# A change to a kernel

A Trainium2 kernel in Tile. Each change is traced through the code before it is run; then its result is given, and at the end why.

## The inputs

From the reference program:

~~~python
D_MODEL = 4096
BATCH = 1
SEQ = 256
DEPTH = 1
GRID_W = 64
CTX_LEN = 256
D_MIX = D_MODEL
W_CONV = D_MIX // 4
W_REC = D_MIX // 4
W_ATT = D_MIX - W_CONV - W_REC
CONV_K = 31
REC_HEADS = 8
REC_BLOCK = W_REC // REC_HEADS
REC_CONV_K = 4
REC_C = 8.0
ATT_HEAD_DIM = 128
ATT_HEADS = W_ATT // ATT_HEAD_DIM
WIN_H = 8
WIN_W = 16
SPLIT_SIZES = (W_CONV, W_CONV, W_CONV, W_REC, W_REC, W_ATT, W_ATT, W_ATT, W_ATT)
N_IN = sum(SPLIT_SIZES)
EPS = 1e-6
kernel_name = "hybrid_conv_rglru_natten_prefix_dit"
_first_inputs = setup_inputs
_narrow_inputs = setup_inputs
~~~

The reference program's inputs, by name, type and shape:

~~~text
x: float32 [1, 256, 4096]
c: float32 [1, 4096]
ctx: float32 [1, 256, 4096]
c_ctx: float32 [4096]
w_ada: float32 [1, 4096, 12288]
b_ada: float32 [1, 12288]
norm_g: float32 [1, 4096]
w_in: float32 [1, 4096, 13312]
conv_w: float32 [1, 31, 1024]
conv_b: float32 [1, 1024]
ln_g: float32 [1, 1024]
ln_b: float32 [1, 1024]
w_pw: float32 [1, 1024, 1024]
b_pw: float32 [1, 1024]
rconv_w: float32 [1, 2, 4, 1024]
rconv_b: float32 [1, 2, 1024]
w_r: float32 [1, 2, 8, 128, 128]
b_r: float32 [1, 2, 1024]
w_i: float32 [1, 2, 8, 128, 128]
b_i: float32 [1, 2, 1024]
lam: float32 [1, 2, 1024]
rpb: float32 [1, 16, 15, 31]
w_out: float32 [1, 4096, 4096]
final_g: float32 [4096]
~~~

## The kernel

This version passes the check below.

~~~python
from contextlib import ExitStack
import numpy as np
import concourse.bass as bass
import concourse.tile as tile
from concourse import mybir
from concourse.masks import make_identity
from concourse._compat import with_exitstack
F32 = mybir.dt.float32
F32R = mybir.dt.float32r
AF = mybir.ActivationFunctionType
ALU = mybir.AluOpType
AX = mybir.AxisListType
PSUM = bass.MemoryType.PSUM
P = 128
D = 4096
KT = D // P
T = 256
EPS = 1e-6
SCALE = P ** -0.5
C_VAL, C_GLU, C_AG, C_RX, C_RG, C_Q, C_K, C_V, C_CG = (
    0, 1024, 2048, 3072, 4096, 5120, 7168, 9216, 11264)
BLOCKS = [1, 2, 3, 3, 3, 4, 4, 4, 4, 4]
PAIRED = 8
NPG, NRAW, NHI = 75, 3, 3
HELD = 12
HP = 200000
ADA_A, ADA_B, CAP = 2.15, 1.2, 4.0
G1, G2, G3 = 0.4, 0.3, 0.4
REC1 = (1, 2, 4, 6, 8)
ORDER = "c0 c1 a0 a1 a2 n a3".split()
@with_exitstack
def tile_hybrid_layer(ctx: ExitStack, tc: tile.TileContext, x, c, cctx_tok, c_ctx, w_ada, b_ada,
                      norm_g, w_in, conv_w, conv_b, ln_g, ln_b, w_pw, b_pw, rconv_w, rconv_b,
                      w_r, b_r, w_i, b_i, lam, rpb, w_out, final_g, masks, out):
    nc = tc.nc
    cp = ctx.enter_context(tc.tile_pool(name="cp", bufs=1))
    wp = ctx.enter_context(tc.tile_pool(name="wp", bufs=2))
    sp = ctx.enter_context(tc.tile_pool(name="sp", bufs=6))
    pg = ctx.enter_context(tc.tile_pool(name="pg", bufs=NPG))
    pp = ctx.enter_context(tc.tile_pool(name="pp", bufs=1, space=PSUM))
    uid = [0]
    off = [0]
    hp = lambda: tc.high_priority(offset=off[0])
    bg = {"q": [], "rate": lambda w: 0.0, "credit": 0.0}
    def background(weight):
        bg["credit"] = min(bg["credit"] + bg["rate"](weight), CAP)
        while bg["q"] and bg["credit"] >= 2.0:
            bg["credit"] -= 2.0
            bg["q"].pop(0)()
    def page(shape, dt=F32, name="pg"):
        uid[0] += 1
        return pg.tile(shape, dt, name=f"{name}_{uid[0]}", tag="pg", bufs=NPG)
    def bank(tag, name):
        uid[0] += 1
        return pp.tile([P, 512], F32, name=f"{name}_{uid[0]}", tag=tag, bufs=5 if tag == "g" else 3)
    def small(n, name):
        uid[0] += 1
        return sp.tile([P, n], F32, name=f"{name}_{uid[0]}", tag="small", bufs=8)
    wada = w_ada[0].rearrange("(k p) n -> p k n", p=P)
    win = w_in[0].rearrange("(k p) n -> p k n", p=P)
    wout = w_out[0].rearrange("(k p) n -> p k n", p=P)
    wpw = w_pw[0].rearrange("(k p) n -> p k n", p=P)
    V, A, S, G = nc.vector, nc.scalar, nc.sync, nc.gpsimd
    ident = cp.tile([P, P], F32, name="ident")
    make_identity(nc, ident)
    cols = cp.tile([P, 5, P], F32, name="cols")
    where = {}
    q128 = lambda v: v.rearrange("(r q) -> r q", q=P)
    cw_rows = conv_w[0].rearrange("k (t q) -> (k t) q", q=P)
    groups = [
        [("c", q128(c[0])), ("c_ctx", q128(c_ctx)), ("norm_g", q128(norm_g[0]))],
        [("b_ada", q128(b_ada[0])), ("ln_g", q128(ln_g[0])), ("b_pw", q128(b_pw[0])),
         ("rcb", rconv_b[0].rearrange("d (t q) -> (d t) q", q=P))],
        [("cw0", cw_rows[0:128])],
        [("cw1", cw_rows[128:248]), ("conv_b", q128(conv_b[0]))],
        [("ln_b", q128(ln_b[0])), ("rcw", rconv_w[0].rearrange("d j (t q) -> (d j t) q", q=P)),
         ("lam", lam[0].rearrange("d (t q) -> (d t) q", q=P)),
         ("b_i", b_i[0].rearrange("d (t q) -> (d t) q", q=P)),
         ("b_r", b_r[0].rearrange("d (t q) -> (d t) q", q=P))],
    ]
    def load_group(gi):
        t = page([P, P], name="rows")
        r = 0
        for name, ap in groups[gi]:
            n = ap.shape[0]
            A.dma_start(t[r:r + n], ap)
            where[name] = (gi, r)
            r += n
        ps = bank("aux", "psc")
        nc.tensor.transpose(ps[:, :r], t[:r], ident[:r, :r])
        V.tensor_copy(cols[:, gi, :r], ps[:, :r])
    def col(name, i, n=1):
        gi, r = where[name]
        return cols[:, gi, r + i:r + i + n]
    load_group(0)
    load_group(1)
    warm = cp.tile([P, 1], F32, name="warm")
    A.activation(warm, ident[:, 0:1], AF.Exp)
    scol = cp.tile([P, 64], F32, name="scol")
    cc64 = cols[:, 0, 0:64]
    V.tensor_scalar(scol, cc64, -80.0, None, ALU.max)
    A.activation(scol, scol, AF.Exp, scale=-1.0)
    V.tensor_scalar(scol, scol, 1.0, None, ALU.add)
    V.reciprocal(scol, scol)
    V.tensor_mul(scol, scol, cc64)
    cpad = [page([P, 16, 32], name="cpad") for _ in range(2)]
    for i in range(2):
        G.memset(cpad[i], 0.0)
        for s in range(2):
            V.tensor_copy(cpad[i][:, :, s:s + 1],
                          scol[:, 32 * s + 16 * i:32 * s + 16 * i + 16].rearrange("p (k o) -> p k o", o=1))
    sel = cp.tile([P, 2], F32, name="sel")
    for s in range(2):
        V.reduce_sum(sel[:, s:s + 1], ident[:, s:P:32], axis=AX.X)
    mask = cp.tile([P, 2, 64], F32, name="mask")
    A.dma_start(mask, masks)
    ones = cp.tile([P, 1], F32, name="ones")
    G.memset(ones, 1.0)
    tiny = cp.tile([P, 1], F32, name="tiny")
    G.memset(tiny, 1e-30)
    modG = cp.tile([P, KT, 2], F32, name="modG")
    modS = cp.tile([P, KT, 2], F32, name="modS")
    gcol = cp.tile([P, KT], F32, name="gcol")
    adas = [page([P, 512], name="adas") for _ in range(2)]
    junk = page([P, 512], name="junk")
    for t in adas + [junk]:
        G.memset(t, 0.0)
    gacc = [cp.tile([P, 512], F32, name=f"gacc{i}") for i in range(2)]
    def accumulate(k, w, n, which):
        for b in which:
            a, s = gacc[b][:, :n], scol[:, 32 * b + k:32 * b + k + 1]
            if k == 0:
                V.tensor_scalar(a, w, s, None, ALU.mult)
            else:
                V.scalar_tensor_tensor(a, w, s, a, ALU.mult, ALU.add)
    def ada_units(k0, s, parts=(0, 1), on_vector=False):
        def fin_(part, st):
            srcs = gacc
            if st is not None:
                srcs = [adas[part]]
                V.tensor_copy(adas[part][:, :s * P], st["ps"][:, :s * P])
            sums = small(8, "sums").rearrange("p (k o) -> p k o", o=2)
            for b, src in enumerate(srcs):
                pm = bank("aux", "psm")
                for i in range(s):
                    nc.tensor.transpose(pm[:, i * P:(i + 1) * P], src[:, i * P:(i + 1) * P], ident)
                if st is None:
                    V.reduce_sum(sums[:, :s, b:b + 1], pm[:, :s * P].rearrange("p (k n) -> p k n", n=P), axis=AX.X)
                else:
                    V.reduce_sum(sums[:, :s], pm[:, :s * P].rearrange("p (k q o) -> p k o q", q=4, o=32)[:, :, 0:2],
                                 axis=AX.X)
            dst = (modG if part == 0 else modS)[:, k0:k0 + s, :]
            ba = col("b_ada", (KT if part == 0 else 0) + k0, s)[:, :, None].to_broadcast([P, s, 2])
            V.tensor_add(dst, sums[:, :s], ba)
            if part == 0:
                V.scalar_tensor_tensor(dst, dst, 1.0, col("norm_g", k0, s)[:, :, None].to_broadcast([P, s, 2]),
                                       ALU.add, ALU.mult)
        units = []
        for part in parts:
            c0 = (D if part == 0 else 0) + k0 * P
            st = {}
            if on_vector:
                def unit(kg, c0=c0):
                    raw = wp.tile([P, 4, 512], F32, name="raw", tag="raw", bufs=NRAW)
                    S.dma_start(raw[:, :, :s * P], wada[:, kg:kg + 4, c0:c0 + s * P])
                    with hp():
                        for j in range(4):
                            accumulate(kg + j, raw[:, j, :s * P], s * P, (0, 1))
                def fin(part=part):
                    with hp():
                        fin_(part, None)
                units += [lambda kg=kg, u=unit: u(kg) for kg in range(0, KT, 4)] + [fin]
                continue
            W = s * P
            kk = 16 // s // 4 * 4
            def unit(kg, W=W, kk=kk, c0=c0, st=st):
                if "ps" not in st:
                    st["ps"] = bank("aux", "psa")
                raw = wp.tile([P, kk, W], F32, name="raw", tag="raw", bufs=NRAW)
                S.dma_start(raw, wada[:, kg:kg + kk, c0:c0 + W])
                with hp():
                    for j in range(kk):
                        k = kg + j
                        q = k % 4
                        nc.tensor.matmul(st["ps"][32 * q:32 * q + 32, :W], cpad[k // 16][:, k % 16, :], raw[:, j, :],
                                         start=(k < 4), stop=(k >= KT - 4))
            units += [lambda kg=kg, u=unit: u(kg) for kg in range(0, KT, kk)]
            def fin(part=part, st=st):
                with hp():
                    fin_(part, st)
            units.append(fin)
        return units
    gated = set()
    def g_units():
        units = []
        for oc in range(8):
            st = {}
            def unit(kg, oc=oc, st=st):
                raw = wp.tile([P, 4, 512], F32, name="raw", tag="raw", bufs=NRAW)
                S.dma_start(raw, wada[:, kg:kg + 4, 2 * D + 512 * oc:2 * D + 512 * oc + 512])
                st["a"] = gacc[oc % 2]
                with hp():
                    for j in range(4):
                        s = scol[:, kg + j:kg + j + 1]
                        if kg + j == 0:
                            V.tensor_scalar(st["a"], raw[:, j], s, None, ALU.mult)
                        else:
                            V.scalar_tensor_tensor(st["a"], raw[:, j], s, st["a"], ALU.mult, ALU.add)
            def fin(oc=oc, st=st):
                pm = bank("aux", "psg")
                for j in range(4):
                    nc.tensor.matmul(pm[:, j:j + 1], st["a"][:, j * P:(j + 1) * P], ones, start=True, stop=True)
                V.tensor_add(gcol[:, 4 * oc:4 * oc + 4], pm[:, 0:4], col("b_ada", 2 * KT + 4 * oc, 4))
                gated.add(oc)
            units += [lambda kg=kg, u=unit: u(kg) for kg in range(0, KT, 4)]
            units.append(fin)
        return units
    def rsqrt(y, v, t):
        A.activation(y, v, AF.Sqrt)
        V.reciprocal(y, y)
        V.tensor_mul(t, y, y)
        V.tensor_mul(t, t, v)
        V.tensor_scalar(t, t, -0.5, 1.5, ALU.mult, ALU.add)
        V.tensor_mul(y, y, t)
    ss = cp.tile([P, 4, 8], F32, name="ss")
    X = {}
    toks = [cctx_tok[0, 0:P], cctx_tok[0, P:2 * P], x[0, 0:P], x[0, P:2 * P]]
    xp = {}
    def load_x(cc):
        for tt in range(4):
            xp[tt, cc] = page([P, 512], name="xp")
            S.dma_start(xp[tt, cc], toks[tt][:, cc * 512:(cc + 1) * 512])
    for cc in range(8):
        load_x(cc)
    for cc in range(8):
        if cc < 2:
            *us, fin = ada_units(0, BLOCKS[0], parts=(cc,))
            for u in us:
                u()
            if cc == 0:
                fin()
        for tt in range(4):
            A.activation(junk, xp[tt, cc], AF.Square, accum_out=ss[:, tt, cc:cc + 1])
        pst = []
        for j in range(4):
            ps = bank("g", "pst")
            for tt in range(4):
                nc.tensor.transpose(ps[:, tt * P:(tt + 1) * P], xp[tt, cc][:, j * P:(j + 1) * P], ident)
            pst.append(ps)
        for j in range(4):
            X[cc * 4 + j] = xp[j, cc]
            V.tensor_copy(xp[j, cc], pst[j])
    off[0] = HP
    with hp():
        rst = cp.tile([P, 4], F32, name="rst")
        V.reduce_sum(rst, ss, axis=AX.X)
        ms, mt = small(4, "ms"), small(4, "mt")
        V.tensor_scalar(ms, rst, 1.0 / D, EPS, ALU.mult, ALU.add)
        rsqrt(rst, ms, mt)
        psr = bank("aux", "psR")
        for tt in range(4):
            nc.tensor.transpose(psr[:, tt * P:(tt + 1) * P], rst[:, tt:tt + 1].to_broadcast([P, P]), ident)
        R = page([P, 512], name="R")
        V.tensor_copy(R, psr)
    fin()
    CH, LH = {}, {}
    def make_h(k):
        h = page([P, 512], name="h")
        CH[k] = page([P, 2, T], F32R, name="ch")
        LH[k] = page([P, 2, T], F32R, name="lh")
        for s, dst in ((1, CH[k]), (0, LH[k])):
            sl = slice(0, T) if s == 1 else slice(T, 2 * T)
            V.scalar_tensor_tensor(h[:, sl], X[k][:, sl], modG[:, k, s:s + 1], R[:, sl], ALU.mult, ALU.mult)
            A.activation(dst[:, 0], h[:, sl], AF.Identity, bias=modS[:, k, s:s + 1])
            V.scalar_tensor_tensor(dst[:, 1], h[:, sl], modS[:, k, s:s + 1], dst[:, 0].bitcast(F32),
                                   ALU.add, ALU.subtract)
        del X[k]
    def weights(view, ks, c0):
        for i in range(0, len(ks), 4):
            kp = ks[i:i + 4]
            raw = wp.tile([P, 4, 512], F32, name="raw", tag="raw", bufs=NRAW)
            S.dma_start(raw[:, :len(kp)], view[:, kp[0]:kp[0] + len(kp), c0:c0 + 512])
            for o in range(0, len(kp), 2):
                n = min(2, len(kp) - o)
                hi = wp.tile([P, 2, 512], F32R, name="hi", tag="hi", bufs=NHI)
                lo = wp.tile([P, 2, 512], F32R, name="lo", tag="lo", bufs=NHI)
                with hp():
                    A.copy(hi[:, :n], raw[:, o:o + n])
                    V.tensor_sub(lo[:, :n], raw[:, o:o + n], hi[:, :n].bitcast(F32))
                yield kp[o:o + n], hi, lo
    def gemm_cm(view, ks, c0, movs):
        nb = 2 * len(movs)
        banks = [bank("g", "gcm") for _ in range(nb)]
        for kp, wh, wl in weights(view, ks, c0):
            for nt in range(4):
                for j, k in enumerate(kp):
                    last = k == ks[-1]
                    seq = [(wh, m, 0) for m in range(len(movs))] + [(wh, m, 1) for m in range(len(movs))] + \
                          [(wl, m, 0) for m in range(len(movs))]
                    for qi, (w, m, part) in enumerate(seq):
                        r = nt * len(movs) + m
                        first = k == ks[0] and qi < len(movs) and r % 2 == 0
                        nc.tensor.matmul(banks[r // 2][:, (r % 2) * T:(r % 2) * T + T],
                                         w[:, j, nt * P:(nt + 1) * P], movs[m][k][:, part],
                                         start=first, stop=last and qi >= 2 * len(movs), skip_group_check=True)
            background(len(movs))
        return banks
    def gemm_tm(view, ks, c0, stats, end=True):
        banks = [bank("g", "gtm") for _ in stats]
        for kp, wh, wl in weights(view, ks, c0):
            for b, (src, t0) in enumerate(stats):
                for j, k in enumerate(kp):
                    hh, hl = src[k][:, 0, t0:t0 + P], src[k][:, 1, t0:t0 + P]
                    first = k == ks[0]
                    last = end and k == ks[-1]
                    nc.tensor.matmul(banks[b], hh, wh[:, j], start=first, stop=False)
                    nc.tensor.matmul(banks[b], hh, wl[:, j], start=False, stop=False)
                    nc.tensor.matmul(banks[b], hl, wh[:, j], start=False, stop=last)
            background(len(stats) / 2)
        return banks
    hbi = cp.tile([P, 16], F32, name="hbi")
    hbr = cp.tile([P, 16], F32, name="hbr")
    nbr = cp.tile([P, 16], F32, name="nbr")
    p4 = cp.tile([P, 16], F32, name="p4")
    n4 = cp.tile([P, 16], F32, name="n4")
    hlb = cp.tile([P, 8], F32, name="hlb")
    hpw = cp.tile([P, 8], F32, name="hpw")
    def columns():
        V.tensor_scalar(hbi, col("b_i", 0, 16), 0.5, None, ALU.mult)
        V.tensor_scalar(hbr, col("b_r", 0, 16), 0.5, None, ALU.mult)
        V.tensor_scalar(nbr, col("b_r", 0, 16), -1.0, None, ALU.mult)
        V.tensor_scalar(hlb, col("ln_b", 0, 8), 0.5, None, ALU.mult)
        V.tensor_scalar(hpw, col("b_pw", 0, 8), 0.5, None, ALU.mult)
        lm = col("lam", 0, 16)
        sA, sB, sC, sD = (small(16, "sfp") for _ in range(4))
        V.tensor_scalar(sA, lm, -1.0, None, ALU.mult)
        V.tensor_tensor(sA, sA, lm, ALU.min)
        A.activation(sA, sA, AF.Exp)
        V.tensor_scalar(sB, sA, 2.0, None, ALU.add)
        V.reciprocal(sB, sB)
        V.tensor_mul(sB, sA, sB)
        V.tensor_mul(sC, sB, sB)
        V.tensor_scalar(sD, sC, 1.0 / 19, 1.0 / 17, ALU.mult, ALU.add)
        for n in (15, 13, 11, 9, 7, 5, 3, 1):
            V.tensor_mul(sD, sD, sC)
            V.tensor_scalar(sD, sD, 1.0 / n, None, ALU.add)
        V.tensor_mul(sD, sD, sB)
        V.tensor_scalar(sD, sD, 2.0, None, ALU.mult)
        V.tensor_scalar(sA, lm, -1.0, 0.0, ALU.mult, ALU.max)
        V.tensor_add(sD, sD, sA)
        V.tensor_scalar(p4, sD, 4.0, None, ALU.mult)
        V.tensor_scalar(n4, sD, -4.0, None, ALU.mult)
    rec = []
    def ybs(n):
        return acc[("r", n // 4), n % 4 // 2 * 2][:, (n % 2) * T:(n % 2) * T + T]
    def recurrence(n):
        if not rec:
            rec.extend([page([P, 512], name="rec") for _ in range(3)] for _ in range(2))
            rec.extend(page([P, 2, 2, P], name="gw") for _ in range(2))
        Xr = acc[("r", n // 4), n % 4]
        x3 = Xr.rearrange("p (s t) -> p s t", s=2)
        gw = rec[2 + n % 2]
        for d in range(2):
            G.dma_start(gw[:, d, 0], w_r[0, d, n])
            G.dma_start(gw[:, d, 1], w_i[0, d, n])
        cis = (n, 8 + n)
        for d in range(2):
            xc = rec[d][0]
            tap = lambda j: col("rcw", (d * 4 + j) * 8 + n)
            xc3 = xc.rearrange("p (s t) -> p s t", s=2)
            V.tensor_scalar(xc, Xr, tap(3 if d == 0 else 0), col("rcb", cis[d]), ALU.mult, ALU.add)
            for s in (1, 2, 3):
                if d == 0:
                    o, i_, w = xc3[:, :, s:], x3[:, :, :T - s], tap(3 - s)
                else:
                    o, i_, w = xc3[:, :, :T - s], x3[:, :, s:], tap(s)
                V.scalar_tensor_tensor(o, i_, w, o, ALU.mult, ALU.add)
        prs = []
        for d in range(2):
            xc, e, ti = rec[d]
            ci = cis[d]
            pr = bank("aux", "pr")
            nc.tensor.matmul(pr, gw[:, d, 0], xc, start=True, stop=True)
            pi = bank("aux", "pi")
            nc.tensor.matmul(pi, gw[:, d, 1], xc, start=True, stop=True)
            A.activation(ti, pi, AF.Tanh, bias=hbi[:, ci:ci + 1], scale=0.5)
            A.activation(e, pr, AF.Relu, bias=nbr[:, ci:ci + 1], scale=-1.0)
            A.activation(pr, pr, AF.Tanh, bias=hbr[:, ci:ci + 1], scale=0.5)
            prs.append(pr)
        for d in range(2):
            xc, e, ti = rec[d]
            A.activation(e, e, AF.Exp, scale=-1.0)
            A.activation(prs[d], prs[d], AF.Abs)
            V.scalar_tensor_tensor(ti, ti, 1.0, xc, ALU.add, ALU.mult)
            V.scalar_tensor_tensor(e, prs[d], 1.0, e, ALU.add, ALU.mult)
        for d in range(2):
            xc, e, ti = rec[d]
            ci = cis[d]
            A.activation(xc, e, AF.Exp, scale=n4[:, ci:ci + 1])
            A.activation(e, e, AF.Tanh, scale=p4[:, ci:ci + 1])
            A.activation(prs[d], xc, AF.Square)
        for d in range(2):
            e = rec[d][1]
            V.scalar_tensor_tensor(e, prs[d], 1.0, e, ALU.add, ALU.mult)
        for d in range(2):
            e = rec[d][1]
            A.activation(e, e, AF.Sqrt, bias=tiny)
        for d in range(2):
            a, e, ti = rec[d]
            V.scalar_tensor_tensor(ti, e, 0.5, ti, ALU.mult, ALU.mult)
            if d == 0:
                V.tensor_tensor_scan(e, a, ti, 0.0, ALU.mult, ALU.add)
            else:
                for s, init in ((0, 0.0), (1, e[:, 0:1])):
                    sl = slice(s * T, s * T + T)
                    V.tensor_tensor_scan(e[:, sl][:, ::-1], a[:, sl][:, ::-1], ti[:, sl][:, ::-1], init,
                                         ALU.mult, ALU.add)
        V.tensor_add(ybs(n), rec[0][1][:, T:], rec[1][1][:, T:])
    acc = {}
    side = [lambda n=n: recurrence(n) for n in range(8)]
    def aside(n=1):
        for _ in range(n):
            if side:
                side.pop(0)()
    def spill(banks, key):
        for i, b in enumerate(banks):
            with hp():
                if (key, i) not in acc:
                    acc[key, i] = page([P, 512], name="acc")
                    A.copy(acc[key, i], b)
                else:
                    V.tensor_add(acc[key, i], acc[key, i], b)
    starts = [sum(BLOCKS[:i]) for i in range(len(BLOCKS))]
    done = set()
    aq = []
    bi = 1
    while bi < len(BLOCKS):
        if bi < PAIRED:
            aq += ada_units(starts[bi], BLOCKS[bi])
        else:
            pe = ada_units(starts[bi], BLOCKS[bi]) + [lambda bi=bi: done.add(bi)]
            bi += 1
            pe += ada_units(starts[bi], BLOCKS[bi], parts=(0,))
            ve = ada_units(starts[bi], BLOCKS[bi], parts=(1,), on_vector=True)
            for i, u in enumerate(pe):
                aq.append(u)
                n = len(ve) * (i + 1) // len(pe) - len(ve) * i // len(pe)
                aq += ve[len(ve) * i // len(pe):][:n]
        aq.append(lambda bi=bi: done.add(bi))
        bi += 1
    gq = g_units()
    bg["q"] = aq + gq
    bg["rate"] = lambda w: ADA_A * w - ADA_B if len(done) + 1 < len(BLOCKS) else G1 * w
    with hp():
        for k in range(BLOCKS[0]):
            make_h(k)
    chunks = [("r", 0), ("k", 0), ("v", 0), ("k", 1), ("v", 1), ("k", 2), ("v", 2), ("k", 3), ("r", 1), ("v", 3)]
    for bi, s in enumerate(BLOCKS):
        k0 = starts[bi]
        ks = list(range(k0, k0 + s))
        more = bi + 1 < len(BLOCKS)
        if not more:
            chunks = sorted(chunks, key=lambda u: u[0] != "r")
        for ci, (kind, i) in enumerate(chunks):
            if kind == "r":
                bk = gemm_cm(win, ks, C_RX + 512 * i, [CH, LH])
            elif kind == "k":
                bk = gemm_cm(win, ks, C_K + 512 * i, [CH])
            else:
                bk = gemm_tm(win, ks, C_V + 512 * i, [(CH, 0), (CH, P), (LH, 0), (LH, P)])
            spill(bk, (kind, i))
            if ci == 8 and more:
                while bi + 1 not in done:
                    bg["q"].pop(0)()
                with hp():
                    for k in range(k0 + s, k0 + s + BLOCKS[bi + 1]):
                        make_h(k)
            if bi == 1 and ci < 3:
                load_group(2 + ci)
            if bi == 2 and ci == 0:
                columns()
            if not more and ci in REC1:
                aside()
    def cw(tap, t):
        r = tap * 8 + t
        return col("cw0", r) if r < 128 else col("cw1", r - 128)
    ALLK = list(range(KT))
    MIX = {}
    def split_mix(k, src):
        MIX[k] = page([P, 2, T], F32R, name="mix")
        A.copy(MIX[k][:, 0], src)
        V.tensor_sub(MIX[k][:, 1], src, MIX[k][:, 0].bitcast(F32))
    def silu2(b):
        t = page([P, 512], name="sil")
        with hp():
            A.activation(t, b, AF.Tanh, scale=0.5)
            V.scalar_tensor_tensor(t, t, 1.0, b, ALU.add, ALU.mult)
        return t
    atts = []
    def attention(h, q, kl, cg):
        i = h % 4
        kc = acc[("k", h // 4), i // 2][:, (i % 2) * T:(i % 2) * T + T]
        if h in (0, 4):
            atts.append([page([P, 6, 64], name="B"), page([P, 512], name="pr"), page([P, 512], name="pr")])
        B3, *Ps = atts[h % len(atts)]
        for rl in range(2):
            G.dma_start(B3[64 * rl:64 * rl + 64],
                        bass.AP(tensor=rpb.tensor, offset=rpb.offset + h * 465 + (5 - rl) * 31 - 48,
                                ap=[[1, 64], [31, 6], [1, 64]]))
        G.tensor_mul(B3, B3, mask[:, 0:1].to_broadcast([P, 6, 64]))
        G.tensor_add(B3, B3, mask[:, 1:2].to_broadcast([P, 6, 64]))
        B = B3.rearrange("p a b -> p (a b)")
        for qt in range(2):
            ps = bank("aux", "sc")
            qq = q[:, qt * P:(qt + 1) * P]
            nc.tensor.matmul(ps[:, :T], qq, kc, start=True, stop=True)
            nc.tensor.matmul(ps[:, T:], qq, kl, start=True, stop=True)
            off = P * (1 - qt)
            V.tensor_add(ps[:, T:], ps[:, T:], B[:, off:off + T])
            nm, sm = small(1, "nm"), small(1, "sm")
            V.reduce_max(nm, ps, axis=AX.X, negate=True)
            A.activation(Ps[qt], ps, AF.Exp, bias=nm, accum_out=sm)
            V.reciprocal(sm, sm)
            V.tensor_scalar(Ps[qt], Ps[qt], sm, None, ALU.mult)
        pt = []
        for kp in range(2):
            ps = bank("aux", "pt")
            for kt in range(2):
                for qt in range(2):
                    nc.tensor.transpose(ps[:, kt * T + qt * P:kt * T + qt * P + P],
                                        Ps[qt][:, (2 * kp + kt) * P:(2 * kp + kt + 1) * P], ident)
            pt.append(ps)
        for kp in range(2):
            A.copy(Ps[kp], pt[kp])
        ps = bank("aux", "y")
        for kt in range(4):
            nc.tensor.matmul(ps[:, :T], acc[("v", h // 4), kt][:, i * P:(i + 1) * P],
                             Ps[kt // 2][:, (kt % 2) * T:(kt % 2) * T + T], start=(kt == 0), stop=(kt == 3))
        cg4 = cg.rearrange("p (r c) -> p r c", c=64)
        V.scalar_tensor_tensor(cg4, cg4, 0.5, ps[:, :T].rearrange("p (r c) -> p r c", c=64)[:, :, ::-1],
                               ALU.mult, ALU.mult)
        split_mix(16 + h, cg)
    def att_group(g):
        kl, q, cg = [], [], []
        for b in gemm_cm(win, ALLK, C_K + 512 * g, [LH]):
            t = page([P, 2, T], name="kl")
            with hp():
                A.copy(t.rearrange("p a b -> p (a b)"), b)
            kl += [t[:, 0], t[:, 1]]
        aside()
        for b in gemm_cm(win, ALLK, C_Q + 512 * g, [LH]):
            t = page([P, 2, T], name="q")
            with hp():
                A.mul(t.rearrange("p a (r c) -> p (a r) c", c=64)[:, :, ::-1],
                      b.rearrange("p (r c) -> p r c", c=64), SCALE)
            q += [t[:, 0], t[:, 1]]
        aside()
        for b in gemm_cm(win, ALLK, C_CG + 512 * g, [LH]):
            t = silu2(b).rearrange("p (a b) -> p a b", a=2)
            cg += [t[:, 0], t[:, 1]]
        aside()
        for i in range(4):
            attention(4 * g + i, q[i], kl[i], cg[i])
    upad, cv = {}, {}
    def conv_in(g):
        vals = []
        for b in gemm_cm(win, ALLK, C_VAL + 512 * g, [LH]):
            t = page([P, 512], name="val")
            with hp():
                A.mul(t, b, 0.5)
            vals.append(t)
        aside()
        for bi, b in enumerate(gemm_cm(win, ALLK, C_GLU + 512 * g, [LH])):
            t = page([P, 512], name="glu")
            with hp():
                A.activation(t, b, AF.Tanh, scale=0.5)
            for j in range(2):
                n = 4 * g + 2 * bi + j
                upad[n] = page([P, T + 30], name="upad")
                G.memset(upad[n][:, 0:15], 0.0)
                G.memset(upad[n][:, T + 15:T + 30], 0.0)
                V.scalar_tensor_tensor(upad[n][:, 15:T + 15], t[:, j * T:j * T + T], 1.0,
                                       vals[bi][:, j * T:j * T + T], ALU.add, ALU.mult)
        aside()
    def conv(n):
        if n % 2 == 0:
            cv[n // 2] = page([P, 2, T], name="cv")
        o = cv[n // 2][:, n % 2]
        V.tensor_scalar(o, upad[n][:, 0:T], cw(0, n), col("conv_b", n), ALU.mult, ALU.add)
        for tap in range(1, 31):
            V.scalar_tensor_tensor(o, upad[n][:, tap:tap + T], cw(tap, n), o, ALU.mult, ALU.add)
    SH = {}
    def conv_ln():
        om = page([P, P], name="om")
        G.memset(om, 1.0 / 1024)
        pm = bank("aux", "mu")
        for n in range(8):
            nc.tensor.matmul(pm[:, :T], om, cv[n // 2][:, n % 2], start=(n == 0), stop=(n == 7))
        t1, t2 = page([P, 2, T], name="lnt"), page([P, 2, T], name="lnt")
        mu, rs, var, tv = t1[:, 0], t1[:, 1], t2[:, 0], t2[:, 1]
        A.copy(mu, pm[:, :T])
        for m in range(4):
            V.tensor_sub(cv[m], cv[m], mu[:, None, :].to_broadcast([P, 2, T]))
        pv = bank("aux", "var")
        sq = page([P, 2, T], name="sq")
        for n in range(8):
            A.activation(sq[:, n % 2], cv[n // 2][:, n % 2], AF.Square)
            nc.tensor.matmul(pv[:, :T], om, sq[:, n % 2], start=(n == 0), stop=(n == 7))
        V.tensor_scalar(var, pv[:, :T], EPS, None, ALU.add)
        rsqrt(rs, var, tv)
        for n in range(8):
            o = cv[n // 2][:, n % 2]
            th = sq[:, n % 2]
            V.scalar_tensor_tensor(o, o, col("ln_g", n), rs, ALU.mult, ALU.mult)
            A.activation(th, o, AF.Tanh, bias=hlb[:, n:n + 1], scale=0.5)
            V.tensor_scalar(o, o, col("ln_b", n), None, ALU.add)
            V.scalar_tensor_tensor(o, th, 1.0, o, ALU.add, ALU.mult)
            SH[n] = page([P, 2, T], F32R, name="sh")
            A.copy(SH[n][:, 0], o)
            V.tensor_sub(SH[n][:, 1], o, SH[n][:, 0].bitcast(F32))
    bg["rate"] = lambda w: G2 * w
    for step in ORDER:
        if step[0] == "a":
            att_group(int(step[1]))
        elif step[0] == "c":
            conv_in(int(step[1]))
            side += [lambda n=n: conv(n) for n in range(4 * int(step[1]), 4 * int(step[1]) + 4)]
        elif step[0] == "n":
            aside(16)
            conv_ln()
        else:
            aside(int(step[1]))
    for g in range(2):
        for bi, b in enumerate(gemm_cm(win, ALLK, C_RG + 512 * g, [LH])):
            t = silu2(b)
            for j in range(2):
                n = 4 * g + 2 * bi + j
                yb = ybs(n)
                V.scalar_tensor_tensor(yb, t[:, j * T:j * T + T], 0.5, yb, ALU.mult, ALU.mult)
                split_mix(8 + n, yb)
    PW = []
    for g in range(2):
        for bi, b in enumerate(gemm_cm(wpw, list(range(8)), 512 * g, [SH])):
            t = page([P, 512], name="pw")
            for j in range(2):
                n = 4 * g + 2 * bi + j
                with hp():
                    V.tensor_scalar(t[:, j * T:j * T + T], b[:, j * T:j * T + T], 0.25, hpw[:, n:n + 1],
                                    ALU.mult, ALU.add)
            PW.append(t)
    for g in range(2):
        for bi, b in enumerate(gemm_cm(win, ALLK, C_AG + 512 * g, [LH])):
            t = silu2(b)
            pw = PW[2 * g + bi]
            V.tensor_mul(pw, pw, t)
            for j in range(2):
                split_mix(4 * g + 2 * bi + j, pw[:, j * T:j * T + T])
    korder = list(range(16, 32)) + list(range(8, 16)) + list(range(8))
    bg["rate"] = lambda w: G3 * w
    s2 = cp.tile([P, 2, 8], F32, name="s2")
    Y = {}
    for oc in range(8):
        c0 = oc * 512
        xr = []
        for tt in range(2):
            t = page([P, 512], name="xr")
            G.dma_start(t, x[0, tt * P:(tt + 1) * P, c0:c0 + 512])
            xr.append(t)
        fg = page([P, 512], name="fg")
        G.dma_start(fg, final_g[c0:c0 + 512][None, :].to_broadcast([P, 512]))
        gl = page([P, 512], name="gl")
        def gate():
            while oc not in gated:
                bg["q"].pop(0)()
            pgl = bank("aux", "pgl")
            for j in range(4):
                nc.tensor.transpose(pgl[:, j * P:(j + 1) * P],
                                    gcol[:, 4 * oc + j:4 * oc + j + 1].to_broadcast([P, P]), ident)
            A.copy(gl, pgl)
        def row(tt, b):
            y = Y[tt, oc] = page([P, 512], name="y")
            with hp():
                V.tensor_mul(y, b, gl)
                V.tensor_add(y, y, xr[tt])
                A.activation(xr[tt], y, AF.Square, accum_out=s2[:, tt, oc:oc + 1])
            V.tensor_mul(y, y, fg)
        if oc < 7:
            bk = gemm_tm(wout, korder, c0, [(MIX, 0), (MIX, P)])
            gate()
            for tt in range(2):
                row(tt, bk[tt])
            continue
        gate()
        bk = gemm_tm(wout, korder[:-HELD], c0, [(MIX, 0), (MIX, P)], end=False)
        held = []
        for i in range(KT - HELD, KT, 2):
            kp = korder[i:i + 2]
            raw = wp.tile([P, 4, 512], F32, name="raw", tag="raw", bufs=NRAW)
            S.dma_start(raw[:, 0:2], wout[:, kp[0]:kp[0] + 2, c0:c0 + 512])
            for j, k in enumerate(kp):
                hi, lo = page([P, 512], F32R, name="hh"), page([P, 512], F32R, name="hl")
                with hp():
                    A.copy(hi, raw[:, j])
                    V.tensor_sub(lo, raw[:, j], hi.bitcast(F32))
                held.append((k, hi, lo))
        for tt in range(2):
            for k, hi, lo in held:
                m = MIX[k][:, :, tt * P:(tt + 1) * P]
                nc.tensor.matmul(bk[tt], m[:, 0], hi, start=False, stop=False)
                nc.tensor.matmul(bk[tt], m[:, 0], lo, start=False, stop=False)
                nc.tensor.matmul(bk[tt], m[:, 1], hi, start=False, stop=k == korder[-1])
            row(tt, bk[tt])
            with hp():
                rf, ms, mt = small(1, "rf"), small(1, "ms"), small(1, "mt")
                V.reduce_sum(rf, s2[:, tt], axis=AX.X)
                V.tensor_scalar(ms, rf, 1.0 / D, EPS, ALU.mult, ALU.add)
                rsqrt(rf, ms, mt)
            for o in range(8):
                y = Y[tt, o]
                if o % 3 == 2:
                    A.mul(y, y, rf)
                else:
                    V.tensor_scalar(y, y, rf, None, ALU.mult)
                S.dma_start(out[0, tt * P:(tt + 1) * P, o * 512:(o + 1) * 512], y)
_INS = ["x", "c", "ctx", "c_ctx", "w_ada", "b_ada", "norm_g", "w_in", "conv_w", "conv_b", "ln_g", "ln_b",
        "w_pw", "b_pw", "rconv_w", "rconv_b", "w_r", "b_r", "w_i", "b_i", "lam", "rpb", "w_out", "final_g"]
def _window():
    qc = 63 - np.arange(P) % 64
    start = np.clip(qc - 8, 0, 48)
    kc = np.arange(64)
    inside = (kc[None, :] >= start[:, None]) & (kc[None, :] < start[:, None] + 16)
    return np.stack([inside, np.where(inside, 0.0, -1e30)], axis=1).astype(np.float32)
def kernel(**inputs):
    import concourse.bacc as _bacc
    from concourse.bass_utils import run_bass_kernel_spmd as _run
    nc = _bacc.Bacc("TRN2", target_bir_lowering=False, num_devices=1)
    arrays, args = {}, []
    def add(name, a):
        a = np.ascontiguousarray(a)
        arrays[name] = a
        args.append(nc.dram_tensor(name, a.shape, mybir.dt.from_np(a.dtype), kind="ExternalInput").ap())
    order = ["x", "c", "ctx", "c_ctx"] + _INS[4:]
    for name in order:
        add(f"in_{name}_dram", inputs[name])
    add("in_masks_dram", _window())
    args.append(nc.dram_tensor("out_0_dram", (1, T, D), F32, kind="ExternalOutput").ap())
    with tile.TileContext(nc, schedule_with_timeline_sim=True) as tc:
        tile_hybrid_layer(tc, *args)
    r = _run(nc, [arrays], core_ids=[0])
    return r.results[0]["out_0_dram"]
~~~

## The check

Each version is built for the chip and then run in the instruction-level simulator with its race detector on. The run must end, and the outputs must be finite and agree with the reference within bounds. A version can fail by a data race, a semaphore race, a deadlock, NaN or inf, wrong values, a read of memory that it has not written, or a refusal by the build. The simulator fills memory that was never written with NaN and refuses most reads of bytes that still belong to an earlier tile. Tile gives a tile its slot at its first write; tiles of one tag take their slots in the order in which the code first writes them, while other ready work may be reordered; a deadlock over slots is found when the kernel is built. The race detector takes semaphore waits and drains, with what follows from them, as order. Queue order serves between TensorE's matmuls and transposes, except in the row-tile case below; on another engine it does not order a compute instruction's write after an earlier compute instruction's read, whatever the distance. It also counts as data races, when nothing orders them, two engines on one PSUM bank and 32-partition quadrant, reads included; two matmuls from different row tiles of one tiling mode into one bank and quadrant; and two Pool instructions in which different Q7 cores both read or both write the same 16 partitions, the cores being counted from each operand's start partition. A wait on an engine's compute instruction covers its earlier compute instructions. Most reads of SBUF or PSUM bytes last written under another tensor's name are refused, padding included.

## Change 1, to the kernel above

~~~diff
--- before.py
+++ after.py
@@ -21,7 +21,7 @@
     0, 1024, 2048, 3072, 4096, 5120, 7168, 9216, 11264)
 BLOCKS = [1, 2, 3, 3, 3, 4, 4, 4, 4, 4]
 PAIRED = 8
-NPG, NRAW, NHI = 75, 3, 3
+NPG, NRAW, NHI, NH4 = 69, 3, 3, 6
 HELD = 12
 HP = 200000
 ADA_A, ADA_B, CAP = 2.15, 1.2, 4.0
@@ -50,6 +50,9 @@
     def page(shape, dt=F32, name="pg"):
         uid[0] += 1
         return pg.tile(shape, dt, name=f"{name}_{uid[0]}", tag="pg", bufs=NPG)
+    def wide(shape, dt=F32, name="wide"):
+        uid[0] += 1
+        return pg.tile(shape, dt, name=f"{name}_{uid[0]}", tag="wide", bufs=NH4)
     def bank(tag, name):
         uid[0] += 1
         return pp.tile([P, 512], F32, name=f"{name}_{uid[0]}", tag=tag, bufs=5 if tag == "g" else 3)
@@ -263,18 +266,21 @@
         R = page([P, 512], name="R")
         V.tensor_copy(R, psr)
     fin()
-    CH, LH = {}, {}
+    H4, CH, LH = {}, {}, {}
     def make_h(k):
-        h = page([P, 512], name="h")
-        CH[k] = page([P, 2, T], F32R, name="ch")
+        h = X[k]
+        H4[k] = wide([P, 2, 2, T], F32R, name="h4")
+        CH[k] = H4[k][:, :, 0]
+        for s in (1, 0):
+            sl = slice(0, T) if s == 1 else slice(T, 2 * T)
+            hi, lo = H4[k][:, 0, 1 - s], H4[k][:, 1, 1 - s]
+            V.scalar_tensor_tensor(h[:, sl], h[:, sl], modG[:, k, s:s + 1], R[:, sl], ALU.mult, ALU.mult)
+            A.activation(hi, h[:, sl], AF.Identity, bias=modS[:, k, s:s + 1])
+            V.scalar_tensor_tensor(lo, h[:, sl], modS[:, k, s:s + 1], hi.bitcast(F32), ALU.add, ALU.subtract)
+        del X[k]
+    def keep_h(k):
         LH[k] = page([P, 2, T], F32R, name="lh")
-        for s, dst in ((1, CH[k]), (0, LH[k])):
-            sl = slice(0, T) if s == 1 else slice(T, 2 * T)
-            V.scalar_tensor_tensor(h[:, sl], X[k][:, sl], modG[:, k, s:s + 1], R[:, sl], ALU.mult, ALU.mult)
-            A.activation(dst[:, 0], h[:, sl], AF.Identity, bias=modS[:, k, s:s + 1])
-            V.scalar_tensor_tensor(dst[:, 1], h[:, sl], modS[:, k, s:s + 1], dst[:, 0].bitcast(F32),
-                                   ALU.add, ALU.subtract)
-        del X[k]
+        A.copy(LH[k], H4[k][:, :, 1].bitcast(F32))
     def weights(view, ks, c0):
         for i in range(0, len(ks), 4):
             kp = ks[i:i + 4]
@@ -304,6 +310,17 @@
                                          w[:, j, nt * P:(nt + 1) * P], movs[m][k][:, part],
                                          start=first, stop=last and qi >= 2 * len(movs), skip_group_check=True)
             background(len(movs))
+        return banks
+    def gemm_both(view, ks, c0):
+        banks = [bank("g", "gcb") for _ in range(4)]
+        for kp, wh, wl in weights(view, ks, c0):
+            for nt in range(4):
+                for j, k in enumerate(kp):
+                    sl = slice(nt * P, (nt + 1) * P)
+                    nc.tensor.matmul(banks[nt], wh[:, j, sl], H4[k][:, 0], start=k == ks[0], stop=False)
+                    nc.tensor.matmul(banks[nt], wh[:, j, sl], H4[k][:, 1], start=False, stop=False)
+                    nc.tensor.matmul(banks[nt], wl[:, j, sl], H4[k][:, 0], start=False, stop=k == ks[-1])
+            background(2)
         return banks
     def gemm_tm(view, ks, c0, stats, end=True):
         banks = [bank("g", "gtm") for _ in stats]
@@ -355,8 +372,10 @@
         return acc[("r", n // 4), n % 4 // 2 * 2][:, (n % 2) * T:(n % 2) * T + T]
     def recurrence(n):
         if not rec:
-            rec.extend([page([P, 512], name="rec") for _ in range(3)] for _ in range(2))
-            rec.extend(page([P, 2, 2, P], name="gw") for _ in range(2))
+            t = [wide([P, 2, 512], name="rec") for _ in range(3)]
+            rec.extend([t[d][:, 0], t[d][:, 1], t[2][:, d]] for d in range(2))
+            gws = wide([P, 2, 2, 2, P], name="gw")
+            rec.extend(gws[:, i] for i in range(2))
         Xr = acc[("r", n // 4), n % 4]
         x3 = Xr.rearrange("p (s t) -> p s t", s=2)
         gw = rec[2 + n % 2]
@@ -462,12 +481,10 @@
         if not more:
             chunks = sorted(chunks, key=lambda u: u[0] != "r")
         for ci, (kind, i) in enumerate(chunks):
-            if kind == "r":
-                bk = gemm_cm(win, ks, C_RX + 512 * i, [CH, LH])
-            elif kind == "k":
-                bk = gemm_cm(win, ks, C_K + 512 * i, [CH])
+            if kind == "v":
+                bk = gemm_tm(win, ks, C_V + 512 * i, [(CH, 0), (CH, P)])
             else:
-                bk = gemm_tm(win, ks, C_V + 512 * i, [(CH, 0), (CH, P), (LH, 0), (LH, P)])
+                bk = gemm_both(win, ks, (C_RX if kind == "r" else C_K) + 512 * i)
             spill(bk, (kind, i))
             if ci == 8 and more:
                 while bi + 1 not in done:
@@ -475,6 +492,9 @@
                 with hp():
                     for k in range(k0 + s, k0 + s + BLOCKS[bi + 1]):
                         make_h(k)
+            if ci == 4:
+                for k in ks:
+                    keep_h(k)
             if bi == 1 and ci < 3:
                 load_group(2 + ci)
             if bi == 2 and ci == 0:
@@ -497,11 +517,11 @@
             V.scalar_tensor_tensor(t, t, 1.0, b, ALU.add, ALU.mult)
         return t
     atts = []
-    def attention(h, q, kl, cg):
+    def attention(h, q, vl, cg):
         i = h % 4
-        kc = acc[("k", h // 4), i // 2][:, (i % 2) * T:(i % 2) * T + T]
         if h in (0, 4):
-            atts.append([page([P, 6, 64], name="B"), page([P, 512], name="pr"), page([P, 512], name="pr")])
+            prs = wide([P, 2, 512], name="pr")
+            atts.append([page([P, 6, 64], name="B"), prs[:, 0], prs[:, 1]])
         B3, *Ps = atts[h % len(atts)]
         for rl in range(2):
             G.dma_start(B3[64 * rl:64 * rl + 64],
@@ -513,8 +533,7 @@
         for qt in range(2):
             ps = bank("aux", "sc")
             qq = q[:, qt * P:(qt + 1) * P]
-            nc.tensor.matmul(ps[:, :T], qq, kc, start=True, stop=True)
-            nc.tensor.matmul(ps[:, T:], qq, kl, start=True, stop=True)
+            nc.tensor.matmul(ps, qq, acc[("k", h // 4), i], start=True, stop=True)
             off = P * (1 - qt)
             V.tensor_add(ps[:, T:], ps[:, T:], B[:, off:off + T])
             nm, sm = small(1, "nm"), small(1, "sm")
@@ -534,19 +553,20 @@
             A.copy(Ps[kp], pt[kp])
         ps = bank("aux", "y")
         for kt in range(4):
-            nc.tensor.matmul(ps[:, :T], acc[("v", h // 4), kt][:, i * P:(i + 1) * P],
+            v = acc[("v", h // 4), kt] if kt < 2 else vl[kt - 2]
+            nc.tensor.matmul(ps[:, :T], v[:, i * P:(i + 1) * P],
                              Ps[kt // 2][:, (kt % 2) * T:(kt % 2) * T + T], start=(kt == 0), stop=(kt == 3))
         cg4 = cg.rearrange("p (r c) -> p r c", c=64)
         V.scalar_tensor_tensor(cg4, cg4, 0.5, ps[:, :T].rearrange("p (r c) -> p r c", c=64)[:, :, ::-1],
                                ALU.mult, ALU.mult)
         split_mix(16 + h, cg)
     def att_group(g):
-        kl, q, cg = [], [], []
-        for b in gemm_cm(win, ALLK, C_K + 512 * g, [LH]):
-            t = page([P, 2, T], name="kl")
+        vl, q, cg = [], [], []
+        for b in gemm_tm(win, ALLK, C_V + 512 * g, [(LH, 0), (LH, P)]):
+            t = page([P, 512], name="vl")
             with hp():
-                A.copy(t.rearrange("p a b -> p (a b)"), b)
-            kl += [t[:, 0], t[:, 1]]
+                A.copy(t, b)
+            vl.append(t)
         aside()
         for b in gemm_cm(win, ALLK, C_Q + 512 * g, [LH]):
             t = page([P, 2, T], name="q")
@@ -560,7 +580,7 @@
             cg += [t[:, 0], t[:, 1]]
         aside()
         for i in range(4):
-            attention(4 * g + i, q[i], kl[i], cg[i])
+            attention(4 * g + i, q[i], vl, cg[i])
     upad, cv = {}, {}
     def conv_in(g):
         vals = []
@@ -733,7 +753,7 @@
 def kernel(**inputs):
     import concourse.bacc as _bacc
     from concourse.bass_utils import run_bass_kernel_spmd as _run
-    nc = _bacc.Bacc("TRN2", target_bir_lowering=False, num_devices=1)
+    nc = _bacc.Bacc("TRN2", target_bir_lowering=False, num_devices=1, dynamic_dma_scratch_size=4096)
     arrays, args = {}, []
     def add(name, a):
         a = np.ascontiguousarray(a)
~~~

### Trace

1. The hunks in order.
 - Constants: `NPG` 75 to 69, new `NH4` = 6.
 - `wide`: new tag of 6 slots in pool `pg`.
 - `make_h`: works in place on `X[k]`, one `H4` tile [P,2,2,T] per k, `CH[k]` a view of it. `keep_h` copies the latent half to an `LH` page.
 - `gemm_both`: four "g" banks, moving operand of 512 columns.
 - `recurrence`: scratch moves from pages to four wide tiles.
 - Block loop: k chunks give 4 banks, v chunks 2; `keep_h` at `ci == 4`.
 - `attention`: `prs` is a wide tile, one 512-column score matmul, latent v from `vl`.
 - `att_group`: computes latent V instead of latent K.
 - `Bacc`: `dynamic_dma_scratch_size=4096`.

2. Space. A wide tile is 2·2·256·4 = 4096 B, so 6 take 24,576 B. Pages shrink by 6·2048 = 12,288 B, for net growth of 12,288 B per partition. The Trainium skill's SBUF page puts the DMA-descriptor scratch at 16 KiB; read as bytes per partition, 4096 returns 16,384 − 4,096 = 12,288 B. The growth is cancelled exactly.

3. Is the smaller scratch enough for the Pool DMAs? The largest run count is the `B3` load: 64 partitions × 6 rows = 384 runs. The skill puts each ring on 16 partitions with 16 B descriptors, so even half of 4096 B on 16 partitions holds 2048. Nothing in the printed lines reaches that.

4. Layout. With s = 1, `1 - s` = 0, so context is column half 0 and latent half 1. `CH[k] = H4[k][:, :, 0]` indexes as [part, T], as `gemm_tm` expects. `H4[k][:, 0]` is 512 contiguous columns, context then latent, which is the old order of `acc[("r", ..)]`. One bank holds 512 fp32, and `start=k == ks[0]` with `stop=False` falls only on the first matmul into each bank; the later ones accumulate. The output is written as [P,512] against [P,2,T]; the counts agree.

5. Values. `acc[("k", g), i]` is now context|latent for head i, so `ps[:, :T]` and `ps[:, T:]` keep their meaning. `vl[kt - 2]` gives the two latent token tiles in the old order. `keep_h` re-rounds already rounded parts, which leaves them unchanged. `hi` is written by ACT before `lo` reads it.

6. Wide slots in the blocks. For blocks of 4, the current block holds 4 and the next wants 4, while 6 exist. `make_h` runs after chunk 8; the third and fourth `hi` writes wait until chunk 9 has read the old tiles. Does chunk 9 need anything of theirs? It needs raw, hi, lo and g banks, and its `acc` pages exist by then. No cycle forms.

7. Wide slots in the last block: 4 `H4` tiles, then in first-write order `gws`, t[0], t[1], t[2]. The first two fit; t[1] waits for chunk 9. Meanwhile pr and pi of d = 0 may hold two aux banks, and a gate `fin` behind them waits. Could that stop the weights through `raw`? Chunks 2 to 9 add 4·2·0.8 + 4·2·0.4 = 9.6 credit, about 5 units. One column group is 9 units, so at most one `fin` stalls, and units after it use the other `gacc`. The weights keep flowing. After the blocks, rec (4) plus two `prs` make 6.

8. Pages in the blocks. Accumulators: r 2·4 = 8, k 4·4 = 16, v 4·2 = 8, total 32. At `ci == 4` of any block X plus LH is 32. With cpad 2, adas 2 and R 1 the sum is 32 + 32 + 5 = 69, exactly `NPG`. The rows pages of block 1 come before its `keep_h`, with 67 held. It fits.

9. Pages after the blocks, the old version first as a check on the counting. REC1 runs recurrences 0 to 4; `conv_in(0)` runs 5 between val and glu, then 6 at its end. Accumulators r0[1], r0[3], r1[1] are dead by upad 3, leaving LH 32 + acc 29 + rec 8 = 69. Add 4 upads, vals[1] and the second glu: 75, the old `NPG` exactly.

10. One old count seems to exceed 75. At `MIX[16]`: 60 + 4 upads + 2 cv + 6 (kl, q, cg) + 3 = 75, and MIX is the 76th. Head 1's scores, however, need no new page, and they release the first q, kl and k pages. So later work may free slots, provided it needs no new page itself.

11. Now the new version in `conv_in(0)`: LH 32 + acc 29 + 4 upads + 2 = 67 of 69. Fits.

12. `conv_in(1)`: two val pages, then `aside()` is recurrence 7, after which r keeps only the tiles `ybs` uses: r0[0], r0[2], r1[0], r1[2]. Base = LH 32 + k 16 + v 8 + r 4 = 60. The recurrence scratch no longer returns pages here, being wide.
 - upads 0 to 3 and two vals: 66.
 - first glu 67, upad 4 68, upad 5 69. Its multiply runs; vals[0] and glu 0 go: 67.
 - second glu 68, upad 6 69.
 - upad 7: `G.memset(upad[n][:, 0:15], 0.0)` is its first write and needs a 70th slot.

13. Can anything free a slot first? vals[1] and the second glu are last read by `V.scalar_tensor_tensor(upad[n][:, 15:T + 15], ...)` for j = 1, which writes upad 7 itself. upads 0 to 3 are read by `conv(0)` to `conv(3)`; conv(0) is popped by the `aside()` after the glu loop and first writes `cv[0]`, a page later in order than upad 7, and the others are later still. `cw` and the columns live in `cp`.

14. The other holders: LH pages are read to the end by the gate GEMMs. The k and v pages are released by attention, which needs `vl`, `q` and `cg` pages, all later in tag order. The r pages wait for `silu2` pages. Gate units touch raw, gacc and aux, no pages. The escape of step 10 is missing here, and the wait closes on itself.

15. Weighing. Layout, banks, wide slots and space hold on the printed lines; the unprinted shape check of the 3-D moving operand is a small risk. The page demand of 70 against 69 in `conv_in(1)` follows from program order on every schedule, and the same counting gives exactly 75 for the passing code. The forecast is a slot deadlock, found while the kernel is built, at the eighth upad.

Verdict before the run: it deadlocks (chance of passing: 8 in 100).

### Result

The version deadlocked.

~~~text
DeadlockException: Deadlock detected!
Tile upad_625_9052 (needed by I-9053, InstMemset from kernel.py::600) is waiting for a slot of tag 'pg' of pool 'pg' (bufs=69); all of that tag's slots are held by acc_100_622, acc_101_624, acc_104_640, acc_105_642, acc_112_684, acc_113_686, acc_114_688, acc_115_690, acc_118_706, acc_119_708, acc_126_755, acc_127_757, acc_128_759, acc_129_761, acc_132_777, acc_133_779, acc_138_823, acc_139_825, acc_140_827, acc_141_829, acc_148_860, acc_150_864, acc_157_903, acc_158_905, acc_90_568, acc_92_572, acc_98_618, acc_99_620, glu_623_9046, lh_120_710, lh_181_1115, lh_182_1117, lh_231_1712, lh_232_1714 [cut]
Tile raw_10163 (needed by I-10164, InstDMACopy from kernel.py::203) is waiting for a slot of tag 'raw' (without tag= or offset=, a tile's tag is its name) of pool 'wp' (bufs=3); all of that tag's slots are held by raw_10047, raw_10105, raw_9989.
Tile hi_10019 (needed by I-10021, InstTensorCopy from kernel.py::294) is waiting for a slot of tag 'hi' (without tag= or offset=, a tile's tag is its name) of pool 'wp' (bufs=3); all of that tag's slots are held by hi_9927, hi_9955, hi_9991.
Tile gcm_638_9924 (needed by I-9943, InstMatmult from kernel.py::309) is waiting for a slot of tag 'g' of pool 'pp' (bufs=5); all of that tag's slots are held by gcm_631_9409, gcm_632_9410, gcm_637_9923, gtm_627_9088, gtm_628_9089.
If the tiles on a line above must be live at the same time, raise bufs= for their tag or give some of them another tag.
  line 767, in kernel: with tile.TileContext(nc, schedule_with_timeline_sim=True) as tc:
~~~

## Trying a fix

Step 12 found it: `upad_625`, its memset at line 600, wants a 70th page while all 69 are held, `glu_623` among them (the holder list is cut). A repair must also cover `att_group(0)`, whose `vl` and `q` pages come before `conv(2)` can take `cv[1]`.

~~~diff
--- before.py
+++ after.py
@@ -563,16 +563,16 @@
     def att_group(g):
         vl, q, cg = [], [], []
-        for b in gemm_tm(win, ALLK, C_V + 512 * g, [(LH, 0), (LH, P)]):
-            t = page([P, 512], name="vl")
+        vt = wide([P, 2, 512], name="vl")
+        for bi, b in enumerate(gemm_tm(win, ALLK, C_V + 512 * g, [(LH, 0), (LH, P)])):
             with hp():
-                A.copy(t, b)
-            vl.append(t)
+                A.copy(vt[:, bi], b)
+            vl.append(vt[:, bi])
         aside()
-        for b in gemm_cm(win, ALLK, C_Q + 512 * g, [LH]):
-            t = page([P, 2, T], name="q")
+        qw = wide([P, 2, 512], name="q")
+        for bi, b in enumerate(gemm_cm(win, ALLK, C_Q + 512 * g, [LH])):
             with hp():
-                A.mul(t.rearrange("p a (r c) -> p (a r) c", c=64)[:, :, ::-1],
+                A.mul(qw[:, bi].rearrange("p (r c) -> p r c", c=64)[:, :, ::-1],
                       b.rearrange("p (r c) -> p r c", c=64), SCALE)
-            q += [t[:, 0], t[:, 1]]
+            q += [qw[:, bi, 0:T], qw[:, bi, T:2 * T]]
         aside()
         for b in gemm_cm(win, ALLK, C_CG + 512 * g, [LH]):
@@ -584,10 +584,8 @@
     upad, cv = {}, {}
     def conv_in(g):
-        vals = []
-        for b in gemm_cm(win, ALLK, C_VAL + 512 * g, [LH]):
-            t = page([P, 512], name="val")
+        vals = wide([P, 2, 512], name="val")
+        for bi, b in enumerate(gemm_cm(win, ALLK, C_VAL + 512 * g, [LH])):
             with hp():
-                A.mul(t, b, 0.5)
-            vals.append(t)
+                A.mul(vals[:, bi], b, 0.5)
         aside()
         for bi, b in enumerate(gemm_cm(win, ALLK, C_GLU + 512 * g, [LH])):
@@ -601,5 +599,5 @@
                 G.memset(upad[n][:, T + 15:T + 30], 0.0)
                 V.scalar_tensor_tensor(upad[n][:, 15:T + 15], t[:, j * T:j * T + T], 1.0,
-                                       vals[bi][:, j * T:j * T + T], ALU.add, ALU.mult)
+                                       vals[:, bi, j * T:j * T + T], ALU.add, ALU.mult)
         aside()
     def conv(n):
~~~

With `vals` wide, `upad` 7 is page 60 + 8 + 1 = 69. In `att_group(0)`, `B` is again 69: 60 + 4 upads + 2 `cv` + 2 `cg` + 1; head 0's scores then free a k page for `MIX[16]`. Wide tiles peak at six: four `rec` plus two `vals`, later two `prs`, `vl` and `q` pairs. SBUF does not grow. The zero margin, and numerics or the reduced DMA scratch that the deadlock hid, remain risks. Chance of passing: 77 in 100.

The patched version passed the check.

The run confirms that the version builds and passes the check; it was not run on a chip. The patch cures the fault: `vals`, `vl` and `q` pairs leave the pages. The page and wide counts of the forecast are not printed by the run, and no hunk was tried alone. Apart from the `vl` pages, all of change 1 stays. Each pair now shares one slot, freed only when both halves are dead. The `cg` pair is another place to gain margin, untried.

## Why change 1 failed

The rule, from the section on the check and the message: a tile takes its slot at its first write, tiles of one tag in code order. So a tile that waits for a slot can be served only by work that needs neither that tile nor a later one of its tag.

In the passing kernel 75 pages covered the same 70 at the eighth padded input.

On a chip. The build stops while the instructions are being ordered, so no program exists and nothing reaches a chip.

The trace in hindsight. The forecast before the run was right. Step 12 decided it, with step 13 closing the escape through `vals[1]`, the glu and `cv[0]`. Recounted and correct: 12,288 B of growth, 69 pages at `ci == 4`, 75 in the old `conv_in(0)`, 9.6 credit, 67 and then 70 pages. Step 2 read the scratch argument as bytes per partition, and step 10 said only that later work "may free slots"; both were partly guesses. The patched version keeps the smaller scratch, the wide recurrence tiles and the 3-D moving operand, so the doubts of steps 2, 3, 6, 7 and 15 are settled for the build and the simulator.

To carry over. When a change lowers a shared tag's slot count or adds live tiles to that tag, recount the live tiles at every later phase, not only where the new number is tight. At each first write that finds the slots full, ask whether all the work that could free a slot waits on that write or on a later tile of the same tag.
